# A change to a kernel

A Trainium2 kernel in raw Bass. Each change is traced through the code before it is run; then its result is given, and at the end why.

## The inputs

From the reference program:

~~~python
D_MODEL = 1024
BATCH = 1
SEQ = 256
DEPTH = 2
A_HEADS = 8
A_HEAD_DIM = 64
A_ROT_DIM = A_HEAD_DIM // 4
A_WIDTH = A_HEADS * A_HEAD_DIM
MOBA_BLOCK = 256
MOBA_TOPK = 3
MOBA_Q_CHUNK = 16
B_HEADS = 8
B_NOPE_DIM = 64
B_ROPE_DIM = 32
B_QK_DIM = B_NOPE_DIM + B_ROPE_DIM
B_V_DIM = 64
B_WIDTH = B_HEADS * B_V_DIM
B_Q_RANK = 384
B_KV_RANK = 256
ATTN_Q_BLOCK = 128
ROPE_THETA = 500000.0
N_BRANCH = 2
EPS = 1e-6
NEG = -1e30
D_FF = 2816
N_EXPERTS = 8
EXPERT_TOPK = 2
N_DENSE = (DEPTH + 1) // 2
N_MOE = DEPTH // 2
IN_SPLITS = (A_WIDTH, A_WIDTH, A_WIDTH, B_Q_RANK, B_KV_RANK, B_ROPE_DIM, N_BRANCH * D_MODEL)
IN_WIDTH = sum(IN_SPLITS)
SPLIT_IDX = tuple(int(v) for v in np.cumsum(IN_SPLITS)[:-1])
kernel_name = "hybrid_moba_mla_gated_moe_block"
_drawn_inputs = setup_inputs
def setup_inputs(seed: int = 0) -> dict:
    key = jax.random.key(seed)
    ks = jax.random.split(key, 24)
    f32 = jnp.float32
    def w(k, shape, fan_in):
        return jax.random.normal(k, shape, f32) * (fan_in ** -0.5)
    def g(k, shape):
        return 1.0 + 0.1 * jax.random.normal(k, shape, f32)
    return {
        "x": jax.random.normal(ks[0], (BATCH, SEQ, D_MODEL), f32),
        "attn_norm": g(ks[1], (DEPTH, D_MODEL)),
        "w_in": w(ks[2], (DEPTH, D_MODEL, IN_WIDTH), D_MODEL),
        "moba_q_norm": g(ks[3], (DEPTH, A_HEAD_DIM)),
        "moba_k_norm": g(ks[4], (DEPTH, A_HEAD_DIM)),
        "mla_cq_norm": g(ks[5], (DEPTH, B_Q_RANK)),
        "w_uq": w(ks[6], (DEPTH, B_Q_RANK, B_HEADS * B_QK_DIM), B_Q_RANK),
        "mla_ckv_norm": g(ks[7], (DEPTH, B_KV_RANK)),
        "w_ukv": w(ks[8], (DEPTH, B_KV_RANK, B_HEADS * (B_NOPE_DIM + B_V_DIM)), B_KV_RANK),
        "mla_q_norm": g(ks[9], (DEPTH, B_QK_DIM)),
        "mla_k_norm": g(ks[10], (DEPTH, B_QK_DIM)),
        "w_branch_a": w(ks[11], (DEPTH, A_WIDTH, D_MODEL), A_WIDTH),
        "w_branch_b": w(ks[12], (DEPTH, B_WIDTH, D_MODEL), B_WIDTH),
        "w_out": w(ks[13], (DEPTH, D_MODEL, D_MODEL), D_MODEL),
        "ffn_norm": g(ks[14], (DEPTH, D_MODEL)),
        "dense_w_gate_up": w(ks[15], (N_DENSE, D_MODEL, 2 * D_FF), D_MODEL),
        "dense_w_down": w(ks[16], (N_DENSE, D_FF, D_MODEL), D_FF),
        "router_w": w(ks[17], (N_MOE, D_MODEL, N_EXPERTS), D_MODEL),
        "expert_w_gate_up": w(ks[18], (N_MOE, N_EXPERTS, D_MODEL, 2 * D_FF), D_MODEL),
        "expert_w_down": w(ks[19], (N_MOE, N_EXPERTS, D_FF, D_MODEL), D_FF),
    }
def setup_inputs(seed=0):
    import zlib
    import numpy as np
    out = dict(_drawn_inputs(seed))
    spreads = {}
    factors = {}
    for name, (base, spread) in spreads.items():
        noise = np.random.default_rng([zlib.crc32(name.encode()), seed]).standard_normal(out[name].shape)
        drawn = base * np.exp(spread * noise) if base else spread * noise
        out[name] = __import__('jax').numpy.asarray(drawn.astype(out[name].dtype))
    for name, factor in factors.items():
        out[name] = (out[name] * factor).astype(out[name].dtype)
    return out
~~~

## The kernel

This version passes the check below. Parts that the changes do not touch are left out, as marked.

~~~python
import math
from contextlib import ExitStack
import numpy as np
import concourse.bass as bass
from concourse import mybir
F32 = mybir.dt.float32
F32R = mybir.dt.float32r
I32 = mybir.dt.int32
BF16 = mybir.dt.bfloat16
ALU = mybir.AluOpType
ACT = mybir.ActivationFunctionType
AX_X = mybir.AxisListType.X
P = 128
D = 1024
T = 256
NT = T // P
DT = D // P
DEPTH = 2
# ... lines 19 to 21 left out
HEADS = 8
A_DIM, A_ROT = 64, 16
B_NOPE, B_ROT, B_V = 64, 32, 64
B_DIM = B_NOPE + B_ROT
WIDTH = HEADS * A_DIM
Q_RANK, KV_RANK = 384, 256
LOW = Q_RANK + KV_RANK + B_ROT
OFF_Q, OFF_K, OFF_V, OFF_LOW = 0, WIDTH, 2 * WIDTH, 3 * WIDTH
OFF_GATE = OFF_LOW + LOW
DFF = 2816
NEXP, TOPK = 8, 2
# ... lines 33 to 35 left out
FF_W = (512, 512, 512, 512, 384, 384)
FF_AT = (0, 512, 1024, 1536, 2048, 2432)
# ... lines 38 to 41 left out
RAW = 3
# ... lines 43 to 63 left out
UNITS = mixer_units(0) + dense_units() + mixer_units(1)
# ... lines 65 to 82 left out
        lo, hi = pieces(FF - 1 if p in (4, 5) else (p - 10) // 6)[p % 2]
# ... lines 84 to 89 left out
CONST = {}
# ... lines 91 to 94 left out
    CONST[_name] = (_at, _at + _n)
    _at += _n
NCONST = _at
# ... lines 98 to 105 left out
    halves = lambda a: (np.asarray(a, np.float32).view(np.uint32) >> 16).astype(np.uint16).view(np.float32)
# ... lines 107 to 113 left out
        both = lambda a, b: np.concatenate([a, b], 1).reshape(NT, P, rot).transpose(1, 0, 2).reshape(P, NT * rot)
# ... lines 115 to 122 left out
        self.bank, self.fill, self.free, self.done = bank, fill, free, done
# ... lines 124 to 126 left out
    def use(self, bank, evacs=1, fills=1):
        t = Tile(bank, self.fills[bank] + 1, self.drains[bank], self.drains[bank] + evacs)
        self.fills[bank] += fills
        self.drains[bank] += evacs
        return t
# ... lines 132 to 134 left out
def trunk(nc, a, out, h_rows):
    banks = Banks(8)
    tile = {}
    def plan_mixer(l):
# ... lines 139 to 142 left out
            tile["cq", l, t] = banks.use(4 + 2 * t)
            tile["ckv", l, t] = banks.use(5 + 2 * t)
# ... lines 145 to 147 left out
        for j, evacs in enumerate((2, 1, 2)):
            tile["lowT", l, j] = banks.use(4 + j, evacs)
        for t, b in enumerate((7, 0)):
            tile["v", l, t] = banks.use(b)
        for half in range(2):
            for t in range(NT):
# ... lines 154 to 159 stand in the diff
        for t in range(NT):
            for half in range(2):
                tile["ukv", l, t, half] = banks.use(4 + 2 * t + half, 2)
# ... lines 163 to 167 left out
                tile["gate", l, k // 2] = banks.use(4 + k // 2 % 2)
# ... lines 169 to 181 left out
                tile["wo", l, t, half] = banks.use(t + 2 * half)
# ... lines 183 to 188 left out
            tile["dense", t, half] = banks.use(4 + 2 * t + half, 1, 0)
# ... lines 190 to 203 left out
    for u, (kind, x0, x1, _) in enumerate(UNITS):
# ... lines 205 to 207 left out
    with ExitStack() as ctx:
        def sb(name, shape, dt=F32):
            return ctx.enter_context(nc.sbuf_tensor(name, shape, dt))
        def sem(name):
            return ctx.enter_context(nc.semaphore(name))
# ... lines 213 to 215 left out
        def over(name, shape, at, dt=F32R):
            return nc.alloc_sbuf_tensor_at(name, shape, dt, offset=at)
        ps = [ctx.enter_context(nc.psum_tensor(f"ps{b}", [P, 512], F32)) for b in range(8)]
        x = sb("x_res", [P, NT, D])
        h = sb("h_scaled", [P, NT, D])
# ... lines 221 to 226 left out
        MIX_COLS = 20224
        mix_at, mix = placed("mix", [P, MIX_COLS])
        cst = sb("cst", [P, NCONST])
        gcol = sb("gcol", [P, 2 * (2 * DT + 5)])
        g_heads = sb("g_heads", [P, DEPTH, 2 * A_DIM + 2 * B_DIM])
        router = sb("router", [P, DT, NEXP])
# ... lines 233 to 239 stand in the diff
        ms_x, rs_x = small[:, 0:2], small[:, 2:4]
        ss_low, rs_low = small[:, 4:8], small[:, 8:12]
        neg_max = small[:, 12:16].rearrange("p (b c) -> p b c", b=2)
        row_max = small[:, 16:20].rearrange("p (b c) -> p b c", b=2)
        ss_h = small[:, 20:84].rearrange("p (w c) -> p w c", w=4)
# ... lines 245 to 249 left out
            top[0] += n
            return top[0] - n
# ... lines 252 to 262 stand in the diff
        qk_b = mix[:, o_qkb:o_qkb + 2 * NT * HEADS * B_DIM].rearrange("p (w t c) -> p w t c", w=2, t=NT)
        o_ta = part(4 * 4 * P)
        qkT_a = mix[:, o_ta:o_ta + 4 * 4 * P].rearrange("p (g c) -> p g c", g=4)
        prod = mix[:, o_ta:o_ta + 4 * T].rearrange("p (b c) -> p b c", b=2)
# ... lines 267 to 279 left out
        d_act = mix[:, o:o + NT * 512].rearrange("p (t c) -> p t c", t=NT)
        o = part(NT * 512)
        d_hid = mix[:, o:o + NT * 512].rearrange("p (t c) -> p t c", t=NT)
# ... lines 283 to 316 left out
        raw_in = [sem(f"raw{r}_in") for r in range(RAW)]
        hi_ready = sem("hi_ready")
        split = sem("split")
        used = sem("used")
# ... lines 321 to 327 stand in the diff
        half_set = sem("half_set")
        gcol_turned = sem("gcol_turned")
        gcol_set = sem("gcol_set")
# ... lines 331 to 337 stand in the diff
        low_rstd = sem("low_rstd")
# ... lines 339 to 342 left out
        sq_used = sem("sq_used")
# ... lines 344 to 354 left out
        d_silu = sem("d_silu")
        d_hid_done = sem("d_hid_done")
# ... lines 357 to 364 left out
        e_silu = sem("e_silu")
# ... lines 366 to 386 left out
        items_known = sem("items_known")
# ... lines 388 to 393 stand in the diff
        def view(b, *shape):
            n = math.prod(shape)
            flat = ps[b][:, 0:n]
            return flat if len(shape) == 1 else flat.rearrange("p (a c) -> p a c", a=shape[0])
        def unit_use(u):
# ... lines 399 to 403 left out
            return filled[tile[t_].bank], tile[t_].fill
        G0 = {"attn": 0, "ffn": DT, "cq": 2 * DT, "ckv": 2 * DT + 3}
        GN = {"attn": DT, "ffn": DT, "cq": 3, "ckv": 2}
        GL = 2 * DT + 5
        def gain(l, name, j):
# ... lines 409 to 415 stand in the diff
            def rows(ap):
                return ap.rearrange("(k p) c -> p k c", p=P)
            def source(kind, x0, x1):
                if kind == "low":
                    return 2, LOW, a["w_in"][x0, x1 * 2 * P:(x1 + 1) * 2 * P, OFF_LOW:OFF_LOW + LOW]
                if kind in ("q", "k", "v"):
                    at = {"q": OFF_Q, "k": OFF_K, "v": OFF_V}[kind]
# ... lines 423 to 432 left out
                if kind == "wo":
                    return 2, D, a["w_out"][x0, x1 * 2 * P:(x1 + 1) * 2 * P, :]
                if kind == "gu":
                    at, w = FF_AT[x0] + (x1 // 2) * DFF, FF_W[x0]
# ... lines 437 to 445 stand in the diff
                k, c, src = source(kind, x0, x1)
                sp.dma_start(raw[r][:, 0:k * c].rearrange("p (k c) -> p k c", k=k), rows(src)).then_inc(raw_in[r], 16)
            def load_up(i, p, e, j, piece, first):
                w, at, half = FF_W[j], FF_AT[j] + (piece // 2) * DFF, piece % 2
                n = (p if first and p < 4 else p - 2) % E_RAW
                dst = e_raw[raw_of(p, first)][:, 0:4 * w].rearrange("p (k c) -> p k c", k=4)
                src = a["expert_w_gate_up"][0, e][half * 4 * P:(half + 1) * 4 * P, at:at + w]
                sp.dma_start(dst, rows(src)).then_inc(unit_in[n], 16)
            def load_dn(p, e, j, piece, first):
                lo, hi = pieces(j)[piece]
                n = (p if first and p < 4 else p - 2) % E_RAW
                dst = e_raw[raw_of(p, first)][:, 0:(hi - lo) * D].rearrange("p (k c) -> p k c", k=hi - lo)
                src = a["expert_w_down"][0, e][FF_AT[j] + lo * P:FF_AT[j] + hi * P, :]
# ... lines 459 to 497 left out
        def _(pe):
            def fill(t):
                pe.wait_ge(drained[t.bank], t.free)
            def start(t):
                if t.free:
                    fill(t)
            def evacuated(t):
                pe.wait_ge(drained[t.bank], t.done)
# ... lines 506 to 519 left out
            def done_with(last, u):
# ... lines 521 to 532 stand in the diff
                    cq, ckv = tile["cq", l, t], tile["ckv", l, t]
                    start(cq)
                    start(ckv)
# ... lines 536 to 581 left out
                for half in range(2):
                    u = U["uq", l, half]
                    ready(u)
                    for t in range(NT):
# ... lines 586 to 589 left out
                        last.then_inc(filled[t_.bank], 1)
                pe.wait_ge(qk_normed, 4 * l + 2)
                for hp in range(4):
                    t_ = tile["aT", l, hp]
                    start(t_)
                    for w in range(2):
                        for t in range(NT):
# ... lines 597 to 602 stand in the diff
                        both = qkT_a[lo:lo + A_DIM, k // 2, :]
                    else:
                        both = qkT_b[0:B_DIM, k - HEADS, :]
                    return both[:, 0:T], both[:, T:2 * T]
                def scores(k):
# ... lines 608 to 612 left out
                    pe.matmul(ps[t_.bank][:, P:3 * P], q[:, P:T], key, start=True, stop=True).then_inc(filled[t_.bank], 1)
# ... lines 614 to 621 left out
                    t_ = tile["gate", l, k // 2]
# ... lines 623 to 736 left out
                            t_ = tile["wo", l, t, half]
# ... lines 738 to 760 left out
                    evacuated(tile["wo", DEPTH - 1, t, half])
# ... lines 762 to 767 left out
            def dense():
# ... lines 769 to 822 left out
                for t in range(NT):
# ... lines 824 to 829 stand in the diff
                                if b == BLOCKS[j] - 1:
# ... lines 831 to 833 left out
            def routing():
# ... lines 835 to 848 left out
                logits(1, 1).then_inc(filled[r_.bank], 1)
                t_ = tile["rank"]
                start(t_)
                chosen, before, every = chosen_b, con("earlier").bitcast(BF16), con("ones").bitcast(BF16)
                bank = ps[t_.bank]
                n_ = tile["total"]
                start(n_)
# ... lines 856 to 861 stand in the diff
                pe.matmul(bank[:, 8:16], before, chosen[:, 1, :], start=False, stop=True, skip_group_check=True).then_inc(filled[t_.bank], 1)
                for t in range(NT):
                    cols = slice(8 * t, 8 * t + 8)
# ... lines 865 to 870 stand in the diff
                pe.matmul(out_, l_hi, w_lo[q][:, cols], start=False, stop=False, skip_group_check=True)
# ... lines 872 to 881 stand in the diff
                    q = split_of(p, first)
                    for kk in range(4):
                        kt = 4 * (piece % 2) + kk
                        last = three_e(ps[piece // 2][:, 0:w], [part_[:, kt, :] for part_ in eT], q,
                                       slice(kk * w, (kk + 1) * w), kt == 0, kt == DT - 1)
                    last.then_inc(e_used, 1)
            def down_e(i, j, first):
# ... lines 889 to 891 left out
                for piece, (lo, hi) in enumerate(pieces(j)):
                    p = dn_pos(j) + piece
                    pe.wait_ge(e_split, unit_no(i, p) + 1)
                    for b in range(lo, hi):
                        for half in range(2):
                            at = (b - lo) * D + half * 512
# ... lines 898 to 911 left out
            def turn_e(i, j, first):
                pe.wait_ge(hid_done, i * FF + (j + 1))
                if not (first and j == 0):
                    pe.wait_ge(e_turned, i * FF + j)
                for b in range(BLOCKS[j]):
                    last = pe.transpose(ps[2][:, b * P:(b + 1) * P], e_hid[:, b * P:(b + 1) * P], ident)
                last.then_inc(turn_done, 1)
# ... lines 919 to 943 left out
            def item(i, first=False):
# ... lines 945 to 947 left out
                if first:
# ... lines 949 to 955 stand in the diff
                    turn_e(i, j, first)
# ... lines 957 to 960 left out
            def finish_items(i):
                pe.wait_ge(e_turned, i * FF + FF)
                pe.wait_ge(e_split, i * PER_ITEM + PER_ITEM)
                for half in range(2):
                    for piece, (lo, hi) in enumerate(pieces(FF - 1)):
                        for b in range(lo, hi):
                            at = (b - lo) * D + half * 512
# ... lines 968 to 981 stand in the diff
            gather_first()
# ... lines 983 to 991 left out
        @block.scalar
# ... lines 993 to 1005 stand in the diff
                    act.wait_ge(*unit_use(u - SPLIT))
                act.copy(w_hi[u % SPLIT][:, 0:SIZE[u]], raw[u % RAW][:, 0:SIZE[u]]).then_inc(hi_ready, 1)
            def square(n, t):
                if n == 0:
                    act.wait_ge(x_in[t], 16)
                for half in range(2) if n else ():
# ... lines 1012 to 1019 stand in the diff
                        kt = 4 * g + m
# ... lines 1021 to 1034 stand in the diff
                hi(u0 + 4)
                hi(u0 + 5)
# ... lines 1037 to 1039 left out
                act.wait_ge(low_sq, 4 * (l + 1))
                for w, name in enumerate("qk"):
                    hi(u0 + 8 + 2 * w)
# ... lines 1043 to 1052 stand in the diff
                    full(t_)
                    for n, r in enumerate(rs):
                        g = gain(l, "cq", r) if r < 3 else gain(l, "ckv", r - 3)
                        act.mul(lowT[0][:, r, :], ps[t_.bank][:, n * T:(n + 1) * T], g).then_inc(lowT_hi_set, 1)
                hi(u0 + 12)
                hi(u0 + 13)
# ... lines 1059 to 1065 stand in the diff
                    for t, (lo, hi_) in enumerate(((0, P), (P, 3 * P))):
                        last = act.activation(pr[:, k % 2, lo:hi_], sc[:, k % 2, lo:hi_], ACT.Exp,
                                              bias=neg_max[:, k % 2, t:t + 1], accum_out=row_sum[:, b, t, hd:hd + 1])
                    last.then_inc(exp_done, 1)
                act.wait_ge(sq_used, 4 * l + 1)
                n = HEADS * B_DIM // 2
                for half in range(2):
                    for t in range(NT):
                        t_ = tile["uq", l, t, half]
                        full(t_)
                        at = (2 * t + half) * n
# ... lines 1077 to 1099 left out
                for t in range(NT):
                    for half in range(2):
                        t_ = tile["ukv", l, t, half]
                        act.wait_ge(drained[t_.bank], t_.done)
                act.wait_ge(sq_used, 4 * l + 2)
# ... lines 1105 to 1107 left out
                for k in range(16):
# ... lines 1109 to 1112 left out
                    copy_out(pT[:, k % 2, :], t_, ps[t_.bank][:, 0:3 * P])
                    if k + 1 < 16:
# ... lines 1115 to 1125 stand in the diff
                        hd = k - B_TURNS[0]
                        t_ = tile["bT", l, hd]
                        full(t_)
                        copy_out(qkT_b[0:B_DIM, hd, :], t_, ps[t_.bank][0:B_DIM, :])
# ... lines 1130 to 1132 left out
                for g in range(8):
                    t_ = tile["gate", l, g]
                    act.wait_ge(drained[t_.bank], t_.done)
                both = gate.rearrange("p (b m) c -> p b (m c)", b=2)
# ... lines 1137 to 1147 left out
            def used_values(l, k):
                if k % 4 == 3:
                    t_ = tile["y", l, k // 4]
                    act.wait_ge(filled[t_.bank], t_.fill)
                else:
                    act.wait_ge(pv_done, 12 * l + k - k // 4 + 1)
            def turned_y(l, b):
                for j in range(2):
                    t_ = tile["yT", l, b, j]
                    full(t_)
                    act.copy(yT[0][:, 4 * b + 2 * j:4 * b + 2 * j + 2, :], view(t_.bank, 2, T)).then_inc(yT_hi_set, 1)
            def dense():
                def silu(j, t):
# ... lines 1161 to 1167 stand in the diff
                        act.copy(d_hidT[j % 2][0][:, 0:BLOCKS[j], t * P:(t + 1) * P],
                                 view((4 if j == 0 else 2) + t, BLOCKS[j], P)).then_inc(d_turned_hi, 1)
                for u in range(U["gu", 0, 0], U["dn", FF - 1, 0]):
                    kind, j, p, _ = UNITS[u]
# ... lines 1172 to 1183 left out
            def copy_high_e(i, p, first=False):
# ... lines 1185 to 1187 left out
                if isinstance(n, int) and n < SPLIT:
                    act.wait_ge(*unit_use(NU - SPLIT + n))
# ... lines 1190 to 1209 stand in the diff
            hi(30)
# ... lines 1211 to 1225 stand in the diff
                act.dma_start(h_rows[t * P:(t + 1) * P, :], h[:, t, :]).then_inc(h_out, 16)
            square(3, 0)
# ... lines 1228 to 1297 left out
        def _(dve):
# ... lines 1299 to 1303 left out
            def full(t_):
                dve.wait_ge(filled[t_.bank], t_.fill)
            def lo(u):
                q, m = u % SPLIT, SIZE[u]
# ... lines 1308 to 1318 stand in the diff
                        kt = 4 * g + m
                        cols = slice(t * P, (t + 1) * P)
                        dve.scalar_tensor_tensor(
                            out=hT_lo[:, kt, cols], in0=ps[t_.bank][:, m * P:(m + 1) * P], scalar=gain(*NORM_GAIN[n], kt),
                            in1=hT_hi[:, kt, cols].bitcast(F32), op0=ALU.mult, op1=ALU.subtract).then_inc(drained[t_.bank], 1)
            def head_pieces(l, w):
# ... lines 1325 to 1332 left out
                rs = rs_h[:, w, :].unsqueeze(2).broadcast_to([P, NT * HEADS, dim])
# ... lines 1334 to 1340 left out
                def scale():
# ... lines 1342 to 1354 left out
            def mixer(l):
                u0 = U["low", l, 0]
                lo(u0 + 4)
                lo(u0 + 5)
# ... lines 1359 to 1364 stand in the diff
                        dve.wait_ge(drained[t_.bank], t_.done)
                        dve.tensor_scalar(low[:, t, lo_:hi], low[:, t, lo_:hi], rs_low[:, 2 * t + j:2 * t + j + 1], None,
                                          ALU.mult).then_inc(low_scaled, 1)
                def sum_squares(w):
                    dve.wait_ge(sq_ready, 4 * l + w + 1)
                    dim = B_DIM if w >= 2 else A_DIM
                    dve.reduce_sum(ss_h[:, w, :], sq[w % 2][:, 0:NT * HEADS * dim].rearrange("p (h c) -> p h c", c=dim),
                                   AX_X).then_inc(sq_used, 1)
# ... lines 1373 to 1398 left out
                for j, rs in enumerate(((0, 1), (2,), (3, 4))):
                    t_ = tile["lowT", l, j]
                    dve.wait_ge(lowT_hi_set, 5 * l + rs[-1] + 1)
                    for n, r in enumerate(rs):
                        g = gain(l, "cq", r) if r < 3 else gain(l, "ckv", r - 3)
                        dve.scalar_tensor_tensor(out=lowT[1][:, r, :], in0=ps[t_.bank][:, n * T:(n + 1) * T], scalar=g,
                                                 in1=lowT[0][:, r, :].bitcast(F32), op0=ALU.mult, op1=ALU.subtract).then_inc(
                            drained[t_.bank], 1)
                lo(u0 + 12)
                heads_a(1)
# ... lines 1409 to 1414 stand in the diff
                sum_squares(3)
                for t in range(NT):
                    for half in range(2):
                        t_ = tile["uq", l, t, half]
                        dve.wait_ge(drained[t_.bank], t_.done)
                def take_y(quad):
# ... lines 1421 to 1425 left out
                    full(t_)
# ... lines 1427 to 1432 stand in the diff
                        dve.wait_ge(yT_hi_set, 4 * l + 2 * b + j + 1)
                        ms = slice(4 * b + 2 * j, 4 * b + 2 * j + 2)
                        dve.tensor_tensor(yT[1][:, ms, :], view(t_.bank, 2, T), yT[0][:, ms, :].bitcast(F32),
                                          ALU.subtract).then_inc(drained[t_.bank], 1)
                pieces_b = head_pieces(l, 2) + head_pieces(l, 3)
                splits = {5 + 2 * n: u0 + 16 + n for n in range(6)}
                for k in range(AHEAD, 16):
                    softmax_max(k)
                    for piece in pieces_b[B_PIECES[k]]:
# ... lines 1442 to 1452 stand in the diff
                def merged_low(m):
                    dve.wait_ge(merged_hi_set, DT * l + m + 1)
                    dve.tensor_tensor(merged[1][:, m, :], prod[:, m % 2, 0:T], merged[0][:, m, :].bitcast(F32),
                                      ALU.subtract).then_inc(merged_ready, 1)
                for m in range(DT):
# ... lines 1458 to 1460 left out
                    if m > 1:
                        dve.wait_ge(merged_ready, DT * l + m - 1)
# ... lines 1463 to 1474 left out
            def add_to_x(t, *key, halves=range(2)):
                for half in halves:
# ... lines 1477 to 1482 left out
                    dve.tensor_tensor(xs, xs, ps[t_.bank][:, :], ALU.add).then_inc(drained[t_.bank], 1)
            def dense():
                def hidden(j, t):
# ... lines 1486 to 1492 stand in the diff
                        cols = slice(t * P, (t + 1) * P)
                        parts = [part_[:, 0:BLOCKS[j], cols] for part_ in d_hidT[j % 2]]
                        dve.tensor_tensor(parts[1], view((4 if j == 0 else 2) + t, BLOCKS[j], P), parts[0].bitcast(F32),
                                          ALU.subtract).then_inc(d_turned, 1)
                for u in range(U["gu", 0, 0], U["dn", FF - 1, 0]):
                    kind, j, p, _ = UNITS[u]
# ... lines 1499 to 1506 left out
            def turned_x(t):
                t_ = tile["xT", t, 1]
                full(t_)
                dve.tensor_copy(xT[:, 4:8, t * P:(t + 1) * P], view(t_.bank, 4, P)).then_inc(drained[t_.bank], 1)
            def gained(t):
                dve.wait_ge(norm_rstd, 6 + t + 1)
                dve.scalar_tensor_tensor(out=h[:, t, :], in0=x[:, t, :], scalar=rs_x[:, t:t + 1], in1=g_row, op0=ALU.mult,
                                         op1=ALU.mult).then_inc(h_gained, 1)
            def low_of_unit(no, raw_, q, m):
                dve.wait_ge(e_hi_ready, no)
                dve.tensor_tensor(w_lo[q][:, 0:m], e_raw[raw_][:, 0:m], w_hi[q][:, 0:m].bitcast(F32),
# ... lines 1518 to 1535 stand in the diff
            dve.tensor_tensor(router[:, :, :], router[:, :, :], ffn.unsqueeze(2).broadcast_to([P, DT, NEXP]),
# ... lines 1537 to 1558 stand in the diff
            add_to_x(0, "wo", 1)
            dve.wait_ge(g_row_in, 16)
            gained(0)
# ... lines 1562 to 1646 left out
            def item(i, first=False):
                for p in range(PER_ITEM):
# ... lines 1649 to 1657 left out
                        turned_low_e(i * FF, BLOCKS[-1])
# ... lines 1659 to 1664 stand in the diff
                    if p > 9 and p % 6 == 0 and p < PER_ITEM:
# ... lines 1666 to 1688 left out
            for k in range(PASSES):
                at = 1 + k * NEXP
                if k:
                    dve.scalar_tensor_tensor(out=route[:, 0:2, at:at + NEXP], in0=sign, scalar=float(-k * CAP), in1=others,
                                             op0=ALU.add, op1=ALU.add)
                for t in range(NT):
                    last = dve.tensor_copy(route[:, 3 + 2 * t, at:at + NEXP], ex[:, t, :])
# ... lines 1696 to 1702 stand in the diff
                item(i)
# ... lines 1704 to 1708 left out
        def _(pool):
            pool.memset(half_neg[:, :], -0.5).then_inc(half_set, 1)
            pool.wait_ge(half_set, 1)
            def rstd(dst, src, parts, ms_sem, n, done):
# ... lines 1713 to 1732 left out
                            t_ = tile["ckv", l, t]
# ... lines 1734 to 1787 left out
~~~

## The check

Each version is built for the chip and then run in the instruction-level simulator with its race detector on. The run must end, and the outputs must be finite and agree with the reference within bounds. A version can fail by a data race, a semaphore race, a deadlock, NaN or inf, wrong values, a read of memory that it has not written, or a refusal by the build. The simulator fills memory that was never written with NaN and refuses most reads of bytes that still belong to an earlier tile.

## Change 1, to the kernel above

~~~diff
--- before.py
+++ after.py
@@ -154,6 +154,7 @@
                 tile["uq", l, t, half] = banks.use(1 + 2 * half + t)
         for hp, b in enumerate((5, 6, 7, 0)):
             tile["aT", l, hp] = banks.use(b)
+        tile["rs", l] = banks.use(3)
         banks.turn = 0
         for k in range(AHEAD):
             tile["s", l, k] = banks.turns(4)
@@ -233,7 +234,8 @@
         small = sb("small", [P, 212])
         half_neg = sb("half_neg", [P, 16])
         chosen_b = sb("chosen_b", [P, NT, NEXP], BF16)[:, :, :]
-        gcol_rows = mix[0:2 * (2 * DT + 5), MIX_COLS - P:MIX_COLS]
+        gcol_first = mix[0:2 * DT, MIX_COLS - 2 * P:MIX_COLS - P]
+        gcol_rest = mix[0:2 * (DT + 5), MIX_COLS - P:MIX_COLS]
         def con(name):
             return cst[:, CONST[name][0]:CONST[name][1]]
         ident = con("ident")
@@ -252,11 +254,15 @@
         o_low = part(2 * NT * WIDTH + 2 * 3 * P)
         low = mix[:, o_low:o_low + NT * LOW].rearrange("p (t c) -> p t c", t=NT)
         y = mix[:, o_low:o_low + 2 * NT * WIDTH].rearrange("p (b t c) -> p b t c", b=2, t=NT)
+        spread = mix[:, o_low + 1536:o_low + 1792].rearrange("p (t c) -> p t c", t=NT)
+        ones_f = mix[:, o_low + 1792:o_low + 1920]
         o_gate = part(2 * DT * T)
         gate = mix[:, o_gate:o_gate + 2 * DT * T].rearrange("p (m c) -> p m c", m=2 * DT)
         sq = [mix[:, o_gate + w * NT * HEADS * B_DIM:o_gate + (w + 1) * NT * HEADS * B_DIM] for w in range(2)]
         o_qka = part(2 * NT * WIDTH)
         qk_a = mix[:, o_qka:o_qka + 2 * NT * WIDTH].rearrange("p (w t c) -> p w t c", w=2, t=NT)
+        warm = mix[:, o_qka:o_qka + T].bitcast(BF16)
+        rs_row = mix[:, o_qka + 2 * NT * WIDTH - T:o_qka + 2 * NT * WIDTH]
         o_v = part(2 * NT * WIDTH)
         v = mix[:, o_v:o_v + 2 * NT * WIDTH].rearrange("p (b t c) -> p b t c", b=2, t=NT)
         o_qkb = part(2 * NT * HEADS * B_DIM)
@@ -321,7 +327,10 @@
         filled = [sem(f"bank{b}_filled") for b in range(8)]
         drained = [sem(f"bank{b}_drained") for b in range(8)]
         x_in = [sem(f"x{t}_in") for t in range(NT)]
+        ident_in = sem("ident_in")
         const_in = sem("const_in")
+        rs_spread = sem("rs_spread")
+        first_gain_in = sem("first_gain_in")
         gain_in = sem("gain_in")
         heads_in = sem("heads_in")
         router_in = sem("router_in")
@@ -331,7 +340,6 @@
         norm_sq = sem("norm_sq")
         norm_ms = sem("norm_ms")
         norm_rstd = sem("norm_rstd")
-        h_scaled = sem("h_scaled")
         hT_hi_set = sem("hT_hi_set")
         low_sq = sem("low_sq")
         low_ms = sem("low_ms")
@@ -388,6 +396,7 @@
         first_sel = sem("first_sel")
         first_rows = sem("first_rows")
         first_staged = sem("first_staged")
+        warm_set = sem("warm_set")
         sel_ready = sem("sel_ready")
         staged = sem("staged")
         dve_step = sem("dve_step")
@@ -409,7 +418,8 @@
             c = DEPTH * G0[name] + l * GN[name] + j
             return gcol[:, c:c + 1]
         NORM_GAIN = ((0, "attn"), (0, "ffn"), (1, "attn"))
-        GAIN_ROW_DMAS = 4
+        GAIN_ROW_DMAS = 3
+        FIRST_GAINS = 2 * DT
         block = ctx.enter_context(nc.Block())
         @block.sync
         def _(sp):
@@ -437,9 +447,21 @@
                     return 4, w, a["dense_w_gate_up"][0, (x1 % 2) * 4 * P:(x1 % 2 + 1) * 4 * P, at:at + w]
                 lo, hi = pieces(x0)[x1]
                 return hi - lo, D, a["dense_w_down"][0, FF_AT[x0] + lo * P:FF_AT[x0] + hi * P, :]
-            for t in range(NT):
+            def load_x(t):
                 sp.dma_start(x[:, t, :], a["x"][0, t * P:(t + 1) * P, :]).then_inc(x_in[t], 16)
+            def load_constants():
+                sp.dma_start(cst[:, P:], a["consts"][:, P:]).then_inc(const_in, 16)
+                at = 0
+                for w, n in (("moba_q_norm", A_DIM), ("moba_k_norm", A_DIM), ("mla_q_norm", B_DIM), ("mla_k_norm", B_DIM)):
+                    sp.dma_start(g_heads[:, :, at:at + n], a[w].partition_broadcast(P)).then_inc(heads_in, 16)
+                    at += n
+                sp.dma_start(router[:, :, :], a["router_w"][0].rearrange("(k p) e -> p k e", p=P)).then_inc(router_in, 16)
+            load_x(0)
             for u, (kind, x0, x1, _) in enumerate(UNITS):
+                if u == 1:
+                    load_x(1)
+                if u == RAW:
+                    load_constants()
                 r = u % RAW
                 if u >= RAW:
                     sp.wait_ge(split, u - RAW + 1)
@@ -521,12 +543,15 @@
                 if used_tile[u] is None:
                     last.then_inc(used, 1)
             def turn_normed(n, t):
-                pe.wait_ge(h_scaled, 2 * n + t + 1)
+                if n == 0:
+                    pe.wait_ge(x_in[t], 16)
                 for g in range(2):
+                    if n:
+                        evacuated(tile["wo", 0, t, g] if n == 1 else tile["dense", t, g])
                     t_ = tile["hT", n, t, g]
                     start(t_)
                     for m in range(4):
-                        last = pe.transpose(ps[t_.bank][:, m * P:(m + 1) * P], h[:, t, (4 * g + m) * P:(4 * g + m + 1) * P], ident)
+                        last = pe.transpose(ps[t_.bank][:, m * P:(m + 1) * P], x[:, t, (4 * g + m) * P:(4 * g + m + 1) * P], ident)
                     last.then_inc(filled[t_.bank], 1)
             def mixer(l):
                 for t in range(NT):
@@ -597,6 +622,11 @@
                             last = pe.transpose(ps[t_.bank][:, (2 * w + t) * P:(2 * w + t + 1) * P],
                                                 qk_a[:, w, t, hp * P:(hp + 1) * P], ident)
                     last.then_inc(filled[t_.bank], 1)
+                pe.wait_ge(rs_spread, l + 1)
+                t_ = tile["rs", l]
+                start(t_)
+                pe.matmul(ps[t_.bank][:, 0:T], ones_f, spread.rearrange("p t c -> p (t c)"), start=True,
+                          stop=True).then_inc(filled[t_.bank], 1)
                 def q_k(k):
                     if k < HEADS:
                         lo = (k % 2) * A_DIM
@@ -824,6 +854,8 @@
                     for p, (lo, hi) in enumerate(pieces(j)):
                         if t == 0:
                             ready(U["dn", j, p])
+                        if t == 1 and p == 1:
+                            turn_normed(2, 0)
                         for b in range(lo, hi):
                             for half in range(2):
                                 last = down(j, p, t, half, b)
@@ -856,6 +888,9 @@
                 total = ps[n_.bank]
                 pe.matmul(total[:, 0:16], before, every[:, 0:16], start=True, stop=False, skip_group_check=True)
                 pe.matmul(total[:, 8:16], every, every[:, 0:8], start=False, stop=False, skip_group_check=True)
+                both = cst[:, CONST["earlier"][0]:CONST["ones"][1]].bitcast(BF16)
+                for _ in range(12):
+                    pe.matmul(ps[1][:, 0:2 * P], before, both, start=True, stop=True)
                 pe.wait_ge(sel_bits, 1)
                 pe.matmul(bank[:, 0:8], before, chosen[:, 0, :], start=True, stop=True, skip_group_check=True)
                 pe.matmul(bank[:, 8:16], every, chosen[:, 0, :], start=True, stop=False, skip_group_check=True)
@@ -865,6 +900,8 @@
                     pe.matmul(total[:, cols], every, chosen[:, 0, :], start=False, stop=False, skip_group_check=True)
                     last = pe.matmul(total[:, cols], every, chosen[:, 1, :], start=False, stop=True, skip_group_check=True)
                 last.then_inc(filled[n_.bank], 1)
+                for _ in range(14):
+                    pe.matmul(ps[1][:, 0:2 * P], before, both, start=True, stop=True)
             def three_e(out_, left, q, cols, first, final):
                 l_hi, l_lo = left
                 pe.matmul(out_, l_hi, w_hi[q][:, cols], start=first, stop=False, skip_group_check=True)
@@ -872,10 +909,14 @@
                 return pe.matmul(out_, l_lo, w_hi[q][:, cols], start=False, stop=final, skip_group_check=True)
             def gate_up_e(i, j, first):
                 w = FF_W[j]
-                if not (first and j == 0):
+                if first and j == 1:
+                    pe.wait_ge(e_silu, 1)
+                elif not (first and j == 0):
                     pe.wait_ge(hid_done, i * FF + j)
                 for piece in range(4):
                     p = up_at(j) + piece
+                    if first and j == 1 and piece == 2:
+                        turn_e(i, 0, first)
                     if first and j == 0 and piece < 2:
                         pe.wait_ge(gath_lo, piece + 1)
                     pe.wait_ge(e_split, unit_no(i, p) + 1)
@@ -949,7 +990,8 @@
                     places(1)
                 else:
                     down_last(i)
-                turn_e(i, 0, first)
+                if not first:
+                    turn_e(i, 0, first)
                 for j in range(1, FF):
                     gate_up_e(i, j, first)
                     down_e(i, j - 1, first)
@@ -968,14 +1010,22 @@
                             last = three_e(ps[4 + half][:, :], [part_[:, b, :] for part_ in e_hidT],
                                            split_of(piece, False), slice(at, at + 512), False, b == BLOCKS[-1] - 1)
                     last.then_inc(e_used, 1)
-            pe.wait_ge(const_in, 16)
+            pe.wait_ge(warm_set, 1)
+            for _ in range(12):
+                pe.matmul(ps[6][:, :], warm[:, 0:P], warm, start=True, stop=True)
+            pe.wait_ge(ident_in, 16)
+            pe.wait_ge(first_gain_in, 16)
+            pe.transpose(ps[7][:, 0:FIRST_GAINS], gcol_first, ident[0:FIRST_GAINS, 0:FIRST_GAINS]).then_inc(gcol_turned, 1)
+            turn_normed(0, 0)
+            for _ in range(12):
+                pe.matmul(ps[6][:, :], warm[:, 0:P], warm, start=True, stop=True)
             pe.wait_ge(gain_in, 16 * GAIN_ROW_DMAS)
-            pe.transpose(ps[7][:, 0:2 * GL], gcol_rows, ident[0:2 * GL, 0:2 * GL]).then_inc(gcol_turned, 1)
-            turn_normed(0, 0)
+            n = 2 * GL - FIRST_GAINS
+            pe.transpose(ps[7][:, FIRST_GAINS:2 * GL], gcol_rest, ident[0:n, 0:n]).then_inc(gcol_turned, 1)
             mixer(0)
             dense()
-            turn_normed(2, 0)
             mixer(1)
+            pe.wait_ge(const_in, 16)
             routing()
             for b in range(8):
                 pe.wait_ge(drained[b], bank_done[b])
@@ -993,13 +1043,17 @@
         def _(act):
             def full(t_):
                 act.wait_ge(filled[t_.bank], t_.fill)
-            act.dma_start(cst[:, :], a["consts"]).then_inc(const_in, 16)
-            for name, w, n in (("attn", "attn_norm", DT), ("ffn", "ffn_norm", DT), ("cq", "mla_cq_norm", 3),
-                               ("ckv", "mla_ckv_norm", 2)):
-                r = DEPTH * G0[name]
-                act.dma_start(gcol_rows[r:r + DEPTH * n, :], a[w].rearrange("l (r c) -> (l r) c", c=P)).then_inc(gain_in, 16)
+            act.dma_start(gcol_first, a["attn_norm"].rearrange("l (r c) -> (l r) c", c=P)).then_inc(first_gain_in, 16)
+            act.dma_start(cst[:, 0:P], a["consts"][:, 0:P]).then_inc(ident_in, 16)
+            for name, w, n in (("ffn", "ffn_norm", DT), ("cq", "mla_cq_norm", 3), ("ckv", "mla_ckv_norm", 2)):
+                r = DEPTH * G0[name] - FIRST_GAINS
+                act.dma_start(gcol_rest[r:r + DEPTH * n, :], a[w].rearrange("l (r c) -> (l r) c", c=P)).then_inc(gain_in, 16)
+            act.wait_ge(half_set, 1)
+            act.activation(ss_h[:, 0, :], half_neg[:, :], ACT.Square)
             def copy_out(dst, t_, src):
                 act.copy(dst, src).then_inc(drained[t_.bank], 1)
+            def scaled_out(dst, t_, src, t):
+                act.mul(dst, src, rs_x[:, t:t + 1]).then_inc(drained[t_.bank], 1)
             def hi(u):
                 act.wait_ge(raw_in[u % RAW], 16 * (u // RAW + 1))
                 if u >= SPLIT:
@@ -1012,8 +1066,8 @@
                     t_ = tile["dense", t, half] if n == 2 else tile["wo", n // 2, t, half]
                     act.wait_ge(drained[t_.bank], t_.done)
                 act.activation(h[:, t, :], x[:, t, :], ACT.Square, scale=1.0 / 32, accum_out=ms_x[:, t:t + 1]).then_inc(norm_sq, 1)
-            def hT_high(n, t):
-                for g in range(2):
+            def hT_high(n, t, halves=range(2)):
+                for g in halves:
                     t_ = tile["hT", n, t, g]
                     full(t_)
                     for m in range(4):
@@ -1021,14 +1075,15 @@
                         act.mul(hT_hi[:, kt, t * P:(t + 1) * P], ps[t_.bank][:, m * P:(m + 1) * P],
                                 gain(*NORM_GAIN[n], kt)).then_inc(hT_hi_set, 1)
             def low_out(l, t):
+                act.wait_ge(norm_rstd, 4 * l + t + 1)
                 for name, j, n, at in (("cq", 0, Q_RANK, 0), ("ckv", 1, KV_RANK, Q_RANK)):
                     t_ = tile[name, l, t]
                     full(t_)
                     c = 2 * t + j
                     act.activation(mix[:, o_gate + c * Q_RANK:o_gate + c * Q_RANK + n], ps[t_.bank][:, 0:n], ACT.Square,
-                                   accum_out=ss_low[:, c:c + 1]).then_inc(low_sq, 1)
+                                   scale=rs_x[:, t:t + 1], accum_out=ss_low[:, c:c + 1]).then_inc(low_sq, 1)
                     m = n if name == "cq" else LOW - Q_RANK
-                    copy_out(low[:, t, at:at + m], t_, ps[t_.bank][:, 0:m])
+                    scaled_out(low[:, t, at:at + m], t_, ps[t_.bank][:, 0:m], t)
             def mixer(l):
                 u0 = U["low", l, 0]
                 low_out(l, 0)
@@ -1043,10 +1098,11 @@
                     for t in range(NT):
                         t_ = tile[name, l, t]
                         full(t_)
-                        last = act.activation(sq[w][:, t * WIDTH:(t + 1) * WIDTH], ps[t_.bank][:, :], ACT.Square)
+                        last = act.activation(sq[w][:, t * WIDTH:(t + 1) * WIDTH], ps[t_.bank][:, :], ACT.Square,
+                                              scale=rs_x[:, t:t + 1])
                         if t == NT - 1:
                             last.then_inc(sq_ready, 1)
-                        copy_out(qk_a[:, w, t, :], t_, ps[t_.bank][:, :])
+                        scaled_out(qk_a[:, w, t, :], t_, ps[t_.bank][:, :], t)
                     hi(u0 + 9 + 2 * w)
                 for j, rs in enumerate(((0, 1), (2,), (3, 4))):
                     t_ = tile["lowT", l, j]
@@ -1059,7 +1115,7 @@
                 for t in range(NT):
                     t_ = tile["v", l, t]
                     full(t_)
-                    copy_out(v[:, 0, t, :], t_, ps[t_.bank][:, :])
+                    scaled_out(v[:, 0, t, :], t_, ps[t_.bank][:, :], t)
                 def exponentials(k):
                     act.wait_ge(max_ready, 16 * l + k + 1)
                     b, hd = k // HEADS, k % HEADS
@@ -1115,11 +1171,6 @@
                         exponentials(k + 1)
                     if k % 2:
                         g = k // 2
-                        t_ = tile["gate", l, g]
-                        full(t_)
-                        if g == 0:
-                            act.wait_ge(sq_used, 4 * l + 4)
-                        copy_out(gate[:, 2 * g:2 * g + 2, :], t_, view(t_.bank, 2, T))
                         if g < 7:
                             hi(u0 + 17 + g)
                     if k in B_TURNS:
@@ -1161,7 +1212,9 @@
                     act.wait_ge(*unit_use(U["gu", j, 1]))
                     if j:
                         act.wait_ge(d_hid_done, 2 * j)
-                    act.activation(d_act[:, t, 0:FF_W[j]], ps[t][:, 0:FF_W[j]], ACT.Silu).then_inc(d_silu, 1)
+                    else:
+                        act.wait_ge(norm_rstd, 2 + t + 1)
+                    act.activation(d_act[:, t, 0:FF_W[j]], ps[t][:, 0:FF_W[j]], ACT.Silu, scale=rs_x[:, t:t + 1]).then_inc(d_silu, 1)
                 def turned_high(j):
                     for t in range(NT):
                         act.wait_ge(d_turn, 2 * j + t + 1)
@@ -1190,20 +1243,16 @@
                 else:
                     act.wait_ge(e_used, n + (1 - SPLIT))
                 act.copy(w_hi[q][:, 0:m], e_raw[raw_of(p, first)][:, 0:m]).then_inc(e_hi_ready, 1)
-            square(0, 0)
-            square(0, 1)
+            act.wait_ge(gcol_set, 1)
+            hT_high(0, 0, (0,))
             hi(0)
-            at = 0
-            for w, n in (("moba_q_norm", A_DIM), ("moba_k_norm", A_DIM), ("mla_q_norm", B_DIM), ("mla_k_norm", B_DIM)):
-                act.dma_start(g_heads[:, :, at:at + n], a[w].partition_broadcast(P)).then_inc(heads_in, 16)
-                at += n
-            act.dma_start(router[:, :, :], a["router_w"][0].rearrange("(k p) e -> p k e", p=P)).then_inc(router_in, 16)
-            act.wait_ge(gcol_set, 1)
-            hT_high(0, 0)
+            hT_high(0, 0, (1,))
             hi(1)
             hi(2)
             hi(3)
             hT_high(0, 1)
+            square(0, 0)
+            square(0, 1)
             mixer(0)
             square(1, 0)
             hi(29)
@@ -1211,15 +1260,15 @@
             hT_high(1, 0)
             hi(31)
             hi(32)
+            hT_high(1, 1)
             square(1, 1)
-            hT_high(1, 1)
             dense()
+            hT_high(2, 0)
+            hi(67)
             square(2, 0)
-            hi(67)
-            hT_high(2, 0)
-            square(2, 1)
             hi(68)
             hT_high(2, 1)
+            square(2, 1)
             mixer(1)
             def keep_rows(t):
                 act.wait_ge(h_gained, t + 1)
@@ -1308,11 +1357,8 @@
                 dve.wait_ge(hi_ready, u + 1)
                 dve.tensor_tensor(w_lo[q][:, 0:m], raw[u % RAW][:, 0:m], w_hi[q][:, 0:m].bitcast(F32),
                                   ALU.subtract).then_inc(split, 1)
-            def normed(n, t):
-                dve.wait_ge(norm_rstd, 2 * n + t + 1)
-                dve.tensor_scalar(h[:, t, :], x[:, t, :], rs_x[:, t:t + 1], None, ALU.mult).then_inc(h_scaled, 1)
-            def hT_low(n, t):
-                for g in range(2):
+            def hT_low(n, t, halves=range(2)):
+                for g in halves:
                     t_ = tile["hT", n, t, g]
                     dve.wait_ge(hT_hi_set, 16 * n + 8 * t + 4 * g + 4)
                     for m in range(4):
@@ -1359,6 +1405,11 @@
                 lo(u0 + 6)
                 lo(u0 + 7)
                 dve.wait_ge(low_rstd, l + 1)
+                dve.wait_ge(norm_rstd, 4 * l + NT)
+                dve.memset(ones_f, 1.0)
+                for t in range(NT):
+                    last = dve.tensor_scalar(spread[:, t, :], ident, rs_x[:, t:t + 1], None, ALU.mult)
+                last.then_inc(rs_spread, 1)
                 for t in range(NT):
                     for j, (lo_, hi) in enumerate(((0, Q_RANK), (Q_RANK, Q_RANK + KV_RANK))):
                         t_ = tile[("cq", "ckv")[j], l, t]
@@ -1409,6 +1460,9 @@
                 lo(u0 + 13)
                 sum_squares(2)
                 lo(u0 + 14)
+                t_ = tile["rs", l]
+                full(t_)
+                dve.tensor_copy(rs_row, ps[t_.bank][:, 0:T]).then_inc(drained[t_.bank], 1)
                 for k in range(AHEAD):
                     softmax_max(k)
                 lo(u0 + 15)
@@ -1427,6 +1481,11 @@
                     dve.tensor_tensor(y[:, b, :, q * T:(q + 1) * T].rearrange("p t (h c) -> p t h c", c=A_DIM),
                                       ps[t_.bank][:, :].rearrange("p (t h c) -> p t h c", t=NT, c=A_DIM),
                                       inv.unsqueeze(3).broadcast_to([P, NT, 4, A_DIM]), ALU.mult).then_inc(drained[t_.bank], 1)
+                def take_gates(g):
+                    t_ = tile["gate", l, g]
+                    full(t_)
+                    dve.tensor_tensor(gate[:, 2 * g:2 * g + 2, :], view(t_.bank, 2, T), rs_row.unsqueeze(1).broadcast_to([P, 2, T]),
+                                      ALU.mult).then_inc(drained[t_.bank], 1)
                 def yT_low(b):
                     for j in range(2):
                         t_ = tile["yT", l, b, j]
@@ -1442,11 +1501,15 @@
                         piece()
                     if k in splits:
                         lo(splits[k])
+                    if k >= 4 and k % 2 == 0:
+                        take_gates(k // 2 - 2)
                     if k >= 6 and (k - 6) % 4 == 0:
                         take_y((k - 6) // 4)
                     if k == 15:
                         yT_low(0)
+                take_gates(6)
                 lo(u0 + 22)
+                take_gates(7)
                 take_y(3)
                 lo(u0 + 23)
                 yT_low(1)
@@ -1486,7 +1549,8 @@
                     dve.wait_ge(d_silu, 2 * j + t + 1)
                     dve.wait_ge(*unit_use(U["gu", j, 3]))
                     w = FF_W[j]
-                    dve.tensor_tensor(d_hid[:, t, 0:w], d_act[:, t, 0:w], ps[2 + t][:, 0:w], ALU.mult).then_inc(d_hid_done, 1)
+                    dve.scalar_tensor_tensor(out=d_hid[:, t, 0:w], in0=ps[2 + t][:, 0:w], scalar=rs_x[:, t:t + 1],
+                                             in1=d_act[:, t, 0:w], op0=ALU.mult, op1=ALU.mult).then_inc(d_hid_done, 1)
                 def turned_low(j):
                     for t in range(NT):
                         dve.wait_ge(d_turned_hi, 2 * j + t + 1)
@@ -1518,18 +1582,20 @@
                                   ALU.subtract).then_inc(e_split, 1)
             def split_low_e(i, p, first=False):
                 low_of_unit(unit_no(i, p) + 1, raw_of(p, first), split_of(p, first), unit_size(p))
-            dve.wait_ge(const_in, 16)
+            dve.memset(mix[:, o_qka:o_qka + T], 1.0).then_inc(warm_set, 1)
             dve.wait_ge(gcol_turned, 1)
-            dve.tensor_copy(gcol[:, :], ps[7][:, 0:2 * GL]).then_inc(gcol_set, 1)
-            normed(0, 0)
+            dve.tensor_copy(gcol[:, 0:FIRST_GAINS], ps[7][:, 0:FIRST_GAINS]).then_inc(gcol_set, 1)
+            dve.wait_ge(gcol_set, 1)
+            hT_low(0, 0, (0,))
             lo(0)
-            dve.wait_ge(gcol_set, 1)
-            hT_low(0, 0)
-            normed(0, 1)
+            hT_low(0, 0, (1,))
+            dve.wait_ge(gcol_turned, 2)
+            dve.tensor_copy(gcol[:, FIRST_GAINS:], ps[7][:, FIRST_GAINS:2 * GL]).then_inc(gcol_set, 1)
             lo(1)
             lo(2)
             lo(3)
             hT_low(0, 1)
+            dve.wait_ge(const_in, 16)
             dve.wait_ge(heads_in, 16 * 4)
             dve.wait_ge(router_in, 16)
             ffn = gcol[:, DEPTH * G0["ffn"] + DT:DEPTH * G0["ffn"] + 2 * DT]
@@ -1537,22 +1603,18 @@
                               ALU.mult).then_inc(router_set, 1)
             mixer(0)
             add_to_x(0, "wo", 0)
-            normed(1, 0)
             lo(29)
             lo(30)
             hT_low(1, 0)
             add_to_x(1, "wo", 0)
             lo(31)
-            normed(1, 1)
             lo(32)
             hT_low(1, 1)
             dense()
             add_to_x(0, "dense")
-            normed(2, 0)
+            hT_low(2, 0)
             lo(67)
             add_to_x(1, "dense")
-            hT_low(2, 0)
-            normed(2, 1)
             lo(68)
             hT_low(2, 1)
             mixer(1)
@@ -1659,6 +1721,7 @@
                     if p == (8 if first else 6):
                         hidden_e(i, 0, unit_no(i, 3) + 1)
                         if first:
+                            gained(1)
                             places_next(1)
                     if p == 9:
                         turned_low_e(i * FF + 1, BLOCKS[0])
@@ -1696,7 +1759,6 @@
             step(last)
             one_hot(1, 1)
             split_low_e(0, 3, True)
-            gained(1)
             item(0, True)
             last = dve.value_load(last_item[0:1, 0:1], min_val=NEXP - 1, max_val=ITEMS - 1)
             with dve.Fori(1, NEXP) as i:
~~~

### Trace

1. The diff in order.
- The plan adds `tile["rs", l]` in bank 3.
- Gain rows split into `gcol_first` (16 rows) and `gcol_rest` (26 rows). New views are `spread`, `ones_f`, `warm` and `rs_row`.
- Semaphores `ident_in`, `rs_spread`, `first_gain_in`, `warm_set` are added; `h_scaled` goes. `GAIN_ROW_DMAS` becomes 3.
- SP takes the constant, head-gain and router loads, and x loads interleave with the units.
- PE transposes `x` instead of `h`, makes a rstd row matmul, moves `turn_normed(2, 0)` into the last dense down loop, adds warm matmuls in ps[6] and ps[1], and moves `turn_e(i, 0, first)`.
- The gain transpose becomes two, both into ps[7].
- ACT applies `rs_x` on evacuation, loses the gate copies and reorders squares.
- DVE loses `normed`, gains `spread`, `rs_row` and `take_gates`, and moves `gained(1)`.

2. Gain columns. GL = 21, so 42 columns; `FIRST_GAINS` = 16 covers DEPTH*G0 to 16, the attn gains. `gcol_rest` has 2*(8+5) = 26 rows; ffn starts at row 0, cq at 32-16 = 16, ckv at 22, ending at 26. The waits are 16 and 48, each on its own semaphore with matching DMAs. The two views occupy different 128-column ranges. Sizes and counts agree.

3. Does the second transpose collide in ps[7]? PE writes columns 0:16 and increments `gcol_turned`; DVE copies `ps[7][:, 0:FIRST_GAINS]`. PE then runs 8 transposes of x and 12 matmuls of 512 columns, and writes columns 16:42. No PE wait on `gcol_set` stands between, so no semaphore orders DVE's first read before this write. The bytes are disjoint, and start=True clears bits, not data (the Trainium skill, PSUM page). That page makes simultaneous access by PE and DVE to one bank an error. DVE's copy is eligible as soon as the first transpose ends, about twenty PE instructions earlier. An overlap needs a delayed DVE; its only earlier instruction is one 256-column memset, already finished because PE waited on `warm_set`. The values are safe and a timed collision is not expected, but the bank ordering remains unproved.

4. Later readers of gcol 16:42. ACT reads cq gains after lowT fills, which depend on `low_scaled` increments from later DVE work. DVE reads `ffn` for the router without waiting for `gcol_set` 2. Between are `lo(1)`, `lo(2)`, `lo(3)` and eight operations of `hT_low(0, 1)`. The Trainium skill's VectorE page reports one intervening DVE operation removes the stale read. If PE reaches `turn_normed(0, 1)` after units 1 to 3, a semaphore chain through `split`, `filled` and `hT_hi_set` also closes it; that call is left out. The value is not stale.

5. Who supplies x to the transposes? For n = 0 PE waits `x_in[t]`. For n = 1 and g = 0, `evacuated(tile["wo", 0, t, 0])` covers columns 0:512; g = 1 covers 512:1024. For n = 2 the dense tiles do the same. This replaces `h_scaled`. In the final down loop at t = 1, p = 1, the t = 0 tiles in banks 4 and 5 have been finished, so DVE can drain them. The hT bank lines are left out.

6. Is the normalisation equivalent? hT is now x times gain. q, k, v and low are linear in it, and ACT scales each by `rs_x[:, t:t+1]`; the squares use `scale=rs_x`. Dense gate uses scale inside Silu, and dense up is multiplied in `hidden`. Tokens lie on partitions in all those. Gates have tokens on the free axis and need a row instead, which `rs_row` gives.

7. The row: `spread[p, t, c] = ident[p, c] * rs_x[p, t]`; ones.T @ spread gives rs of token t*128+c on every partition, shape [128, 256]. The writes precede `rs_spread`, one increment per layer, and PE waits l+1. `low` ends at o_low+1344; spread starts at 1536 and `ones_f` ends at 1920, inside y's 2048 columns. `take_y` writes y later, after PE work that follows the row matmul in program order. `rs_row` is the last 256 columns of qk_a; PE's aT transposes read those before the rs matmul, and DVE waits that fill. A reduced matmul dtype may round rs slightly, which affects gates only.

8. Same-engine reads: `take_gates(0)` at k = 4 reads `rs_row`. Score tiles turn through banks 0 to 3; a bank-3 score fill waits for the rs drain and DVE waits for the score. Several DVE instructions stand between in any case.

9. Gates: g = 0 to 5 at k = 4, 6, ..., 14, then 6 and 7. PE gate g alternates banks 4 and 5, so gate 2 waits for gate 0's drain. ACT's old copy at k = 2g+1 is now DVE at k = 2g+4, a lag of three. That lag may stall PE if the PE stream puts gate fills ahead of scores, but yT and bT placement is not visible; take_y begins at k = 6, after gate 1 is taken. Gate overlays sq: at k = 3 DVE's `scale()` for w = 3 waits for the `head_rstd` that Pool raises after `sq_used` 4l+4, ahead of `take_gates(0)` at k = 4, so dropping ACT's `sq_used` wait is covered. ACT still waits for all eight drains before reading gate.

10. rstd reuse. Mixer reads need `norm_rstd` 4l+t+1, with n = 2l. Dense needs 2+t+1, with n = 1. DVE `hidden` waits on `d_silu`, which follows that wait. `rs_x` for n = 2 is rewritten only after `square(2, t)`, which waits for dense drains that follow DVE's last hidden read. Squares write h, which PE's `turn_normed` no longer reads.

11. Warm matmuls: `warm` is memset before `warm_set`; ps[6] has no reader then, and qk_a is overwritten only after later PE fills. ps[1] in routing has no pending reader among printed lines. `evacuated` for wo precedes the ps[1] matmuls in routing.

12. First item: PE waits `e_silu` 1 before rewriting ps[0], then `turn_e` waits `hid_done` 1 before piece 2 rewrites ps[1]. `hid_done` 1 comes from DVE at p = 8, which is unit piece 2 of j = 1: DVE needs `e_hi_ready` for it, not PE's use of it, unless slot reuse binds; those positions are left out. `gained(1)` at p = 8 needs `keep_rows(1)` on ACT to lie late enough; that line is left out also.

13. The riskiest new access is the second ps[7] transpose, separated from DVE's read by disjoint columns and long PE work rather than by a wait. The arithmetic, bytes and counts close elsewhere. The forecast is a narrow pass, with a bank race the main alternative.

Verdict before the run: it passes the check (chance of passing: 56 in 100).

### Result

The version failed with a data race.

~~~text
PsumBankConflict: PSUM bank conflict (core 0): PE WRITE(ps7) and the earlier DVE READ(ps7) both use PSUM bank 7, partitions 0-31, and nothing orders them: the earlier instruction is DVE instruction #2 and engine PE is only synchronized with DVE instructions through #1.
Prior Instruction I-8308 : DVE TensorCopy wait:S[gcol_turned]>=1 out=[dt.float32@gcol_set:[[42, 128], [1, 16]]] in=[dt.float32@ps7_set:[[512, 128], [1, 16]]]  update:S[gcol_set]++1
Current Instruction I-1063 :  PE Matmult wait:S[gain_in]>=48 out=[dt.float32@ps7_set+16:[[512, 128], [1, 26]]] in=[dt.float32@cst_set:[[1026, 26], [1, 26]], dt.float32@mix_set+20096:[[20224, 26], [1, 128]]] start_tensor_calc=True stop_tensor_calc=True is_transpose=True tile_size=(32, 128) tile_position=(0, 0)  update:S[gcol_turned]++1
  F
~~~

## Trying a fix

Step 3 found the bank: PE's `gcol_rest` transpose writes `ps7_set+16` after `gain_in>=48`, while DVE instruction #2, the copy of 16 columns that ends in `gcol_set`, may still read ps7. PE has synchronised with DVE only through #1, the `warm_set` memset. Disjoint columns do not help; PE must wait for that copy.

~~~diff
--- before.py
+++ after.py
@@ -1021,6 +1021,8 @@
                 pe.matmul(ps[6][:, :], warm[:, 0:P], warm, start=True, stop=True)
             pe.wait_ge(gain_in, 16 * GAIN_ROW_DMAS)
+            pe.wait_ge(gcol_set, 1)
             n = 2 * GL - FIRST_GAINS
             pe.transpose(ps[7][:, FIRST_GAINS:2 * GL], gcol_rest, ident[0:n, 0:n]).then_inc(gcol_turned, 1)
+            pe.wait_ge(gcol_set, 2)
             mixer(0)
             dense()
~~~

The wait for `gcol_set` 1 puts the first DVE read before the second write; the wait for 2 guards the second read against the next tile in bank 7 and orders later gain readers behind PE's fills. DVE reaches both copies using only `turn_normed(0, 0)`, ACT and unit 0, so no cycle forms. A second fault could remain in the gate lag, the ps[1] warm matmuls or the moved `turn_e`, whose surrounding lines are left out. Chance of passing: 73 in 100.

The patched version passed the check.

The run bears out the two waits together; neither was run alone, and the patched version was not run on a chip. `pe.wait_ge(gcol_set, 1)` orders exactly the pair that the message names. `pe.wait_ge(gcol_set, 2)` answers no message and adds an order before `mixer(0)`; whether the next tile in bank 7 needed it rests on left-out lines. "using only" is false: the second copy also needs the gain loads and PE's second transpose.

## Why change 1 failed

The check demands an order between two engines' accesses to one PSUM bank and the same partitions, whichever columns they touch. Before the change there was one gain transpose, and PE's next work waited for `h_scaled`, which DVE raised in `normed(0, 0)` after its copy. The change removed that wait and added a second write.

On a chip. The Trainium skill's PSUM page says PE and DVE on one bank and quadrant at the same time raise `PSUM_COLLISION` even at disjoint columns. A chip would be harmed only if DVE's short copy were late enough to overlap; some twenty PE instructions lie between, so whether it happens is not run.

The trace in hindsight. Step 3 found the exact pair, stated that no PE wait on `gcol_set` stands between, and cited the bank rule. It then weighed likely timing: "a timed collision is not expected". The statement of the check says that the simulator runs with its race detector on and that a data race fails a version, so the missing wait, and not the likely timing, decided the case. Step 13 kept the pair as its riskiest access and said it was separated by "long PE work rather than by a wait", which is a finding of a race, yet the verdict was a pass.

Step 4's wording is loose in one place: one intervening DVE operation is the skill's measured remedy for a same-engine stale read on the chip, not a general guarantee. No message faults that read. In the patched version PE waits for the second copy before `mixer(0)`, so a later PE fill that DVE or ACT waits for comes after it as well.

To carry over. When two engines access one PSUM bank in the same partition quadrant, look for a wait, direct or through a chain of later instructions and other engines, that puts one access before the other; disjoint columns and intervening instructions of one engine do not order the pair.
